# A change to a kernel

A Trainium2 kernel in raw Bass. Each change is traced through the code before it is run; then its result is given, and at the end why.

## The inputs

From the reference program:

~~~python
D_MODEL = 1024
BATCH = 1
SEQ = 256
DEPTH = 1
GRID_W = 64
SSM_HEADS = 16
SSM_HEAD_DIM = 64
SSM_INNER = SSM_HEADS * SSM_HEAD_DIM
SSM_GROUPS = 2
SSM_STATE = 128
SSM_CONV = 5
SSM_CHUNK = 128
CONV_CH = SSM_INNER + 2 * SSM_GROUPS * SSM_STATE
ATTN_HEADS = 8
ATTN_KV_HEADS = 2
ATTN_HEAD_DIM = 128
ATTN_Q_WIDTH = ATTN_HEADS * ATTN_HEAD_DIM
ATTN_KV_WIDTH = ATTN_KV_HEADS * ATTN_HEAD_DIM
ATTN_Q_BLOCK = 128
ROPE_THETA = 10000.0
ROPE_AXIS_DIM = ATTN_HEAD_DIM // 2
N_BRANCHES = 2
Z_END = SSM_INNER
XBC_END = Z_END + CONV_CH
DTF_END = XBC_END + SSM_HEADS
DTB_END = DTF_END + SSM_HEADS
Q_END = DTB_END + ATTN_Q_WIDTH
K_END = Q_END + ATTN_KV_WIDTH
V_END = K_END + ATTN_KV_WIDTH
IN_COLS = V_END + N_BRANCHES * D_MODEL
SPLITS = [Z_END, XBC_END, DTF_END, DTB_END, Q_END, K_END, V_END]
N_EXPERTS = 32
TOP_K = 4
D_EXPERT = D_MODEL
SWIGLU_LIMIT = 7.0
SWIGLU_ALPHA = 1.702
MOE_BLOCK = 128
NORM_EPS = 1e-6
kernel_name = "hybrid_ssd_axial_gqa_moe_encoder"
~~~

The reference program's inputs, by name, type and shape:

~~~text
x: float32 [1, 256, 1024]
g_mix: float32 [1, 1024]
w_in: float32 [1, 1024, 6176]
conv_w: float32 [1, 5, 1536]
conv_b: float32 [1, 1536]
dt_bias_f: float32 [1, 16]
dt_bias_b: float32 [1, 16]
a_log_f: float32 [1, 16]
a_log_b: float32 [1, 16]
d_skip: float32 [1, 16]
g_ssm: float32 [1, 1024]
q_norm_g: float32 [1, 128]
k_norm_g: float32 [1, 128]
w_br_ssm: float32 [1, 1024, 1024]
w_br_attn: float32 [1, 1024, 1024]
w_out: float32 [1, 1024, 1024]
g_ffn: float32 [1, 1024]
w_router: float32 [1, 1024, 32]
b_router: float32 [1, 32]
w_mlp1: float32 [1, 32, 1024, 2048]
b_mlp1: float32 [1, 32, 2048]
w_mlp2: float32 [1, 32, 1024, 1024]
b_mlp2: float32 [1, 32, 1024]
g_final: float32 [1024]
~~~

## The kernel

This version passes the check below. Parts that the changes do not touch are left out, as marked.

~~~python
# ... lines 1 to 3 stand in the diff
F32 = mybir.dt.float32
I32 = mybir.dt.int32
ALU = mybir.AluOpType
ACT = mybir.ActivationFunctionType
AXX = mybir.AxisListType.X
P = 128
D = 1024
SEQ = 256
TT = SEQ // P
KD = D // P
# ... lines 14 to 21 left out
AD = 128
# ... lines 23 to 26 left out
NE = 32
TOPK = 4
DE = D
LIMIT = 7.0
ALPHA = 1.702
EPS = 1e-6
CAP = 64
NPASS = SEQ // CAP
NEG = -1e30
# ... lines 36 to 44 stand in the diff
N_ROWS = R_CW + CONV * XBC_TILES
C_ID, C_LE, C_GE, C_ONE, C_NEGF, C_ZERO, C_NEGB = (P * i for i in range(7))
# ... lines 47 to 53 stand in the diff
    c = np.zeros((P, N_CONST), np.float32)
    c[:, C_ID:C_ID + P] = r[:, None] == r[None, :]
    c[:, C_LE:C_LE + P] = r[:, None] <= r[None, :]
    c[:, C_GE:C_GE + P] = r[:, None] >= r[None, :]
    c[:, C_ONE:C_ONE + P] = 1.0
# ... lines 59 to 64 stand in the diff
    for axis, pos in enumerate((tok // 64, tok % 64)):
        ang = (pos.astype(np.float32)[:, None] * inv).astype(np.float32)
        cos, sin = np.cos(ang).astype(np.float32), np.sin(ang).astype(np.float32)
# ... lines 68 to 71 left out
                c[:, C_SIN + o:C_SIN + o + half] = sign * sin[t * P:(t + 1) * P]
    return c
def encoder_layer(nc, x, g_mix, w_in, conv_w, conv_b, dt_bias_f, dt_bias_b, a_log_f, a_log_b, d_skip,
# ... lines 75 to 87 stand in the diff
        siluz = over[:, 7168:9216].rearrange("p (m l) -> p m l", m=KD)
        b1raw = over[0:NE, 7168:9216]
        qk = over[:, 9216:11776].rearrange("p (t n) -> p t n", t=TT)
        kT = over[:, 11776:12288].rearrange("p (h l) -> p h l", h=KVH)
# ... lines 92 to 97 stand in the diff
        dskr = sb("dskr", [8, 2])
        dske = sb("dske", [8, P])
        b1T = sb("b1T", [P, NE, 16])
# ... lines 101 to 112 left out
        arena = sb("arena", [P, 10000])
# ... lines 114 to 119 left out
        probT = arena[:, 7680:8192].rearrange("p (i q) -> p i q", i=TT)
        ropeb = arena[:, 3584:4096].rearrange("p (t n) -> p t n", t=TT)
        xp = arena[:, 8192:9232].rearrange("p (b m l) -> p b m l", b=2, m=2)
# ... lines 123 to 146 stand in the diff
        over_i = sb("over_i", [P, 1], I32)
        ident = cst[:, C_ID:C_ID + P]
        m_le = cst[:, C_LE:C_LE + P]
# ... lines 150 to 156 stand in the diff
        gfin_in = sem("gfin_in"); out_done = sem("out_done")
        act_step = sem("act_step"); dve_step = sem("dve_step"); pool_step = sem("pool_step")
        moe_dve_step = sem("moe_dve_step")
        dsk_ready = sem("dsk_ready"); prm_ready = sem("prm_ready"); prm_taken = sem("prm_taken")
        xsq_ready = sem("xsq_ready"); xr_ready = sem("xr_ready"); h_ready = sem("h_ready")
        hT_psum = sem("hT_psum"); hT_ready = sem("hT_ready")
        unit_taken = sem("unit_taken")
        xp_ready = sem("xp_ready"); conv_done = sem("conv_done"); silu_done = sem("silu_done")
        dt_psum = sem("dt_psum"); dt_in = sem("dt_in"); dt_exp = sem("dt_exp"); a_ready = sem("a_ready")
        acs_psum = sem("acs_psum"); acsN_ready = sem("acsN_ready"); acsT_psum = sem("acsT_psum")
        acsT_ready = sem("acsT_ready")
        xN_psum = sem("xN_psum"); xN_ready = sem("xN_ready"); cb_psum = sem("cb_psum"); cb_ready = sem("cb_ready")
        qsq_ready = sem("qsq_ready"); qr_ready = sem("qr_ready"); roped_ready = sem("roped_ready")
        qT_psum = sem("qT_psum"); qT_ready = sem("qT_ready")
        seg_psum = sem("seg_psum"); seg_masked = sem("seg_masked"); seg_exp = sem("seg_exp"); g_ready = sem("g_ready")
        sc_psum = sem("sc_psum"); sc_max = sem("sc_max"); sc_exp = sem("sc_exp"); prob_ready = sem("prob_ready")
        probT_psum = sem("probT_psum"); probT_ready = sem("probT_ready")
        o_psum = sem("o_psum"); o_ready = sem("o_ready")
        y_psum = sem("y_psum"); yz_ready = sem("yz_ready"); ysq_ready = sem("ysq_ready"); ysq_added = sem("ysq_added")
        yg_ready = sem("yg_ready")
        gate_ready = sem("gate_ready")
        ssq_psum = sem("ssq_psum"); ssq_ready = sem("ssq_ready"); rB_ready = sem("rB_ready")
        mix_ready = sem("mix_ready"); x1sq_ready = sem("x1sq_ready")
        x1r_ready = sem("x1r_ready"); h2_ready = sem("h2_ready"); h2T_psum = sem("h2T_psum"); h2T_ready = sem("h2T_ready")
# ... lines 181 to 202 stand in the diff
            if n < U_Z:
                return cols(w_in[0], XBC0 + n * UW)
            if n < U_K:
# ... lines 206 to 219 left out
        w1v = w_mlp1[0].rearrange("e (k p) n -> e p k n", p=P)
        w2v = w_mlp2[0].rearrange("e (k p) n -> e p k n", p=P)
        def k_view(s):
            return ring[:, s, :].rearrange("p (k n) -> p k n", k=KD)
        def chain(eng, semaphore, base=0):
            n = [0]
            def link(ins):
                n[0] += 1
                ins.then_inc(semaphore, 1)
                eng.wait_ge(semaphore, base + n[0])
            link.count = n
            return link
        block = ctx.enter_context(nc.Block())
        @block.sync
        def _(sp):
# ... lines 235 to 241 stand in the diff
                    k = 2 * (q - KD)
                    src = w2v[bass.ds(e, 1), :, k:k + 2, :].rearrange("a p k n -> (a p) k n")
                dst = ring[:, s, :] if q < KD else ring[:, s, :].rearrange("p (k n) -> p k n", k=2)
                sp.dma_start(dst, src).then_inc(slot_full[s], 16)
            for n in range(N_MIX):
# ... lines 247 to 264 stand in the diff
            sp.dma_start(out[0, P:SEQ, :], hN[:, 1, :]).then_inc(out_done, 16)
            sp.wait_ge(out_done, 32)
        @block.tensor
        def _(pe):
# ... lines 269 to 272 left out
            nc.tensor.transpose(bank[6][:, N_ROWS:N_ROWS + 8], dske[:, :], ident[0:8, 0:8]).then_inc(prm_ready, 1)
# ... lines 274 to 278 left out
            def to_T(ready, psum_sem):
# ... lines 280 to 442 left out
            for t in range(TT):
                for hf in range(2):
                    nc.tensor.matmul(bank[2 + 2 * t + hf][:, :], wT[:, t * P:(t + 1) * P], b2s[:, hf * 512:(hf + 1) * 512],
                                     start=True, stop=True).then_inc(b2_psum, 1)
# ... lines 447 to 517 stand in the diff
            act.dma_start(xres[:, :, :], x[0].rearrange("(t p) d -> p t d", p=P)).then_inc(x_in, 16)
            act.dma_start(cst[:, :], consts).then_inc(c_in, 16)
            for r, src in ((R_GMIX, g_mix[0].rearrange("(k p) -> k p", p=P)), (R_GSSM, g_ssm[0].rearrange("(k p) -> k p", p=P)),
                           (R_GFFN, g_ffn[0].rearrange("(k p) -> k p", p=P)), (R_CB, conv_b[0].rearrange("(k p) -> k p", p=P)),
                           (R_CW, conv_w[0].rearrange("j (k p) -> (j k) p", p=P))):
                act.dma_start(prm[r:r + src.shape[0], :], src).then_inc(row_in, 16)
# ... lines 524 to 526 left out
            at = 0
            for v in (dt_bias_f, dt_bias_b, a_log_f, a_log_b, b_router, k_norm_g, q_norm_g):
                act.dma_start(vec[:, at:at + v.shape[1]], v[0].partition_broadcast(P)).then_inc(vec_in, 16)
# ... lines 530 to 573 left out
            def qT_copy(v):
                act.wait_ge(qT_psum, v + 1)
                dst = kT if v == 0 else qT[:, 2 * v - 2:2 * v, :]
# ... lines 577 to 592 left out
            def score_exps(h):
# ... lines 594 to 596 left out
                for t in range(TT):
                    last = nc.scalar.activation(prob[:, t, :], bank[4][:, t * 256:(t + 1) * 256], ACT.Exp,
                                                bias=stat[:, 12 + t:13 + t], scale=float(AD) ** -0.5,
# ... lines 600 to 603 left out
            for g in range(8):
                act.wait_ge(unit_done, U_G + g + 1)
                nc.scalar.activation(sig[:, 2 * g:2 * g + 2, :], bank[(U_G + g) % 2][:, :].rearrange("p (m l) -> p m l", m=2),
                                     ACT.Exp, scale=-1.0).then_inc(unit_taken, 1)
# ... lines 608 to 610 left out
                nc.scalar.activation(probT[:, :, :], bank[5][:, :].rearrange("p (i q) -> p i q", i=TT), ACT.Copy).then_inc(probT_ready, 1)
# ... lines 612 to 615 left out
                nc.scalar.activation(qT[:, g, :], bank[6][:, 0:256], ACT.Copy).then_inc(o_ready, 1)
                act.wait_ge(yz_ready, 2 * g + 2)
                if g >= 1:
                    act.wait_ge(ysq_added, g)
                nc.scalar.activation(sqb, xbcT[:, g, :], ACT.Square).then_inc(ysq_ready, 1)
                nc.scalar.activation(xbcT[:, g, :], xbcT[:, g, :], ACT.Copy, scale=prmT[:, R_GSSM + g:R_GSSM + g + 1]).then_inc(yg_ready, 1)
# ... lines 622 to 653 stand in the diff
        def _(pool):
            link = chain(pool, pool_step)
            link(nc.gpsimd.memset(xp, 0.0))
# ... lines 657 to 664 left out
            rsqrt_mean(0, TT, D).then_inc(xr_ready, 1)
# ... lines 666 to 679 left out
        def _(dve):
# ... lines 681 to 695 left out
            for u in range(6):
                dve.wait_ge(unit_taken, U_XBC + u + 1)
                for j in range(CONV):
                    for mm in range(2):
                        m = 2 * u + mm
                        wcol = prmT[:, R_CW + j * XBC_TILES + m:R_CW + j * XBC_TILES + m + 1]
                        src = xp[:, u % 2, mm, j:j + SEQ]
# ... lines 703 to 727 left out
            def rope(v):
# ... lines 729 to 738 left out
                for t in range(TT):
                    cosv = cst[:, C_COS + t * AD:C_COS + (t + 1) * AD].unsqueeze(1).to_broadcast([P, 2, AD])
                    V.tensor_tensor(new[:, t], raw[:, t], cosv, ALU.mult)
                    for hf in range(2):
                        o = hf * 32
                        sn = cst[:, C_SIN + t * AD:C_SIN + (t + 1) * AD].rearrange("p (a c) -> p a c", a=2)[:, :, o:o + 32]
# ... lines 745 to 813 left out
            for u in range(4):
                n = U_BA + u
                dve.wait_ge(unit_done, n + 1)
                V.tensor_tensor(hT[:, 2 * u:2 * u + 2, :], bank[n % 2][:, :].rearrange("p (m l) -> p m l", m=2),
                                sig[:, KD + 2 * u:KD + 2 * u + 2, :], ALU.mult).then_inc(unit_taken, 1)
            dve.wait_ge(unit_taken, U_BS)
            dve.wait_ge(rB_ready, 1)
            for u in range(4):
                n = U_BS + u
                dve.wait_ge(unit_done, n + 1)
                s = sig[:, 2 * u:2 * u + 2, :]
                link(V.tensor_tensor(s, s, rB.unsqueeze(1).to_broadcast([P, 2, SEQ]), ALU.mult))
# ... lines 826 to 840 stand in the diff
            for t in range(TT):
                last = V.max(top8[:, t, :], lgt[:, t, :])
            link(last)
            V.tensor_scalar(stat[:, 26:28], top8[:, :, 0:1].rearrange("p t a -> p (t a)"), -1.0, None, ALU.mult)
            for t in range(TT):
                v4 = top8[:, t, TOPK - 1:TOPK]
                V.tensor_scalar(msk[:, t, :], lgt[:, t, :], v4, None, ALU.is_gt)
# ... lines 848 to 853 stand in the diff
                last = V.tensor_tensor_scan(eqc[:, t, :], eqm[:, t, :], eqm[:, t, :], 0.0, ALU.add, ALU.bypass)
            link(last)
# ... lines 856 to 858 left out
            V.tensor_tensor(msk, msk, eqm, ALU.add).then_inc(w_ready, 1)
# ... lines 860 to 868 left out
            link(V.memset(rankm[:, :, :], -1.0))
            link(V.tensor_tensor(rankm[:, :, 0:NE], bank[7][:, 0:2 * NE].rearrange("p (t e) -> p t e", t=TT), msk, ALU.mult))
# ... lines 871 to 923 stand in the diff
                V.scalar_tensor_tensor(hN[:, t, :], xres[:, t, :], stat[:, 30 + t:31 + t], gfin, ALU.mult, ALU.mult).then_inc(fin_ready, 1)
_INS = ["x", "g_mix", "w_in", "conv_w", "conv_b", "dt_bias_f", "dt_bias_b", "a_log_f", "a_log_b", "d_skip",
# ... lines 926 to 946 left out
~~~

## The check

Each version is built for the chip and then run in the instruction-level simulator with its race detector on. The run must end, and the outputs must be finite and agree with the reference within bounds. A version can fail by a data race, a semaphore race, a deadlock, NaN or inf, wrong values, a read of memory that it has not written, or a refusal by the build. The simulator fills memory that was never written with NaN and refuses most reads of bytes that still belong to an earlier tile. The race detector takes semaphore waits and drains, with what follows from them, as order. Queue order serves between TensorE's matmuls and transposes, except in the row-tile case below; on another engine it does not order a compute instruction's write after an earlier compute instruction's read, whatever the distance. It also counts as data races, when nothing orders them, two engines on one PSUM bank and 32-partition quadrant, reads included; two matmuls from different row tiles of one tiling mode into one bank and quadrant; and two Pool instructions in which different Q7 cores both read or both write the same 16 partitions, the cores being counted from each operand's start partition. A wait on an engine's compute instruction covers its earlier compute instructions. Most reads of SBUF or PSUM bytes last written under another tensor's name are refused, padding included.

## Change 1, to the kernel above

~~~diff
--- before.py
+++ after.py
@@ -1,3 +1,4 @@
+import math
 import concourse.bass as bass
 from concourse import mybir
 from contextlib import ExitStack
@@ -36,9 +37,15 @@
 UW = 256
 UNIT = KD * UW
 RING_MIX = 10
-RING = 16
+RING = 8
 EXP_UNITS = 12
 BODY = 4
+NSPLIT = 4
+DIRECT = (3, 9)
+SPLIT = tuple(q for q in range(EXP_UNITS) if q not in DIRECT)
+SPE = len(SPLIT)
+BF16 = mybir.dt.bfloat16
+F32R = mybir.dt.float32r
 U_XBC, U_Z, U_K, U_Q, U_V, U_G, U_BA, U_BS, U_O = 0, 6, 10, 11, 15, 16, 24, 28, 32
 N_MIX = 36
 R_GMIX, R_GSSM, R_GFFN, R_CB, R_CW = 0, 8, 16, 24, 36
@@ -47,7 +54,9 @@
 C_IOTA = 7 * P
 C_COS = C_IOTA + CAP
 C_SIN = C_COS + TT * AD
-N_CONST = C_SIN + TT * AD
+C_SUM = C_SIN + TT * AD
+N_CONST = C_SUM + CAP
+SLAB = 212000
 def shape_constants():
     import numpy as np
     r = np.arange(P)
@@ -59,6 +68,7 @@
     c[:, C_NEGF:C_NEGF + P] = np.where(r[:, None] > r[None, :], NEG, 0.0)
     c[:, C_NEGB:C_NEGB + P] = np.where(r[:, None] < r[None, :], NEG, 0.0)
     c[:, C_IOTA:C_IOTA + CAP] = np.arange(CAP)[None, :]
+    c[:, C_SUM:C_SUM + CAP] = (r[:, None] % CAP) == np.arange(CAP)[None, :]
     half = AD // 4
     inv = np.float32(10000.0) ** (-np.arange(0, AD // 2, 2, dtype=np.float32) / np.float32(AD // 2))
     tok = np.arange(SEQ)
@@ -75,13 +85,24 @@
                   g_ssm, q_norm_g, k_norm_g, w_br_ssm, w_br_attn, w_out, g_ffn, w_router, b_router,
                   w_mlp1, b_mlp1, w_mlp2, b_mlp2, g_final, consts, out):
     with ExitStack() as ctx:
-        def sb(name, shape, dt=F32):
-            return ctx.enter_context(nc.sbuf_tensor(name, shape, dt))
+        base = -(-nc.sbuf_base // 32) * 32
+        ctx.enter_context(nc.sbuf_tensor("slab", [P, (SLAB + 32) // 4], F32))
+        top = [base]
+        place_of = {}
+        def sb(name, shape, dt=F32, at=None):
+            size = int(math.prod(shape[1:])) * mybir.dt.size(dt)
+            off = top[0] if at is None else at
+            place_of[name] = off
+            if at is None:
+                top[0] += -(-size // 32) * 32
+                assert top[0] <= base + SLAB
+            return nc.alloc_sbuf_tensor_at(name, shape, dt, offset=off)
         def sem(name):
             return ctx.enter_context(nc.semaphore(name))
         bank = [ctx.enter_context(nc.psum_tensor(f"bank{i}", [P, 512], F32)) for i in range(8)]
-        ring = sb("ring", [P, RING, UNIT])
-        over = ring[:, RING_MIX:RING, :].rearrange("p a b -> p (a b)")
+        ring = sb("ring", [P, RING_MIX, UNIT])
+        over = sb("over", [P, 12288])
+        split = sb("split", [P, NSPLIT, 2, UNIT], F32R, at=place_of["ring"] + RING * UNIT * 4)
         sig = over[:, 0:4096].rearrange("p (m l) -> p m l", m=16)
         roped = over[:, 0:2560].rearrange("p (t n) -> p t n", t=TT)
         xbcT = over[:, 4096:7168].rearrange("p (m l) -> p m l", m=XBC_TILES)
@@ -92,6 +113,9 @@
         xres = sb("xres", [P, TT, D])
         hN = sb("hN", [P, TT, D])
         hT = sb("hT", [P, KD, SEQ])
+        xs = sb("xs", [P, KD, P], F32R, at=place_of["hN"])
+        as_ = sb("as", [P, KD, P], F32R, at=place_of["hN"] + KD * P * 4)
+        hb3 = sb("hb3", [P, TT, D], BF16, at=place_of["hT"])
         cst = sb("cst", [P, N_CONST])
         prm = sb("prm", [P, P])
         prmT = sb("prmT", [P, N_ROWS + 8])
@@ -123,24 +147,27 @@
         sqacc = arena[:, 9232:9488]
         sqb = arena[:, 9488:9744]
         rB = arena[:, 9744:10000]
-        slotP = arena[:, 0:256].rearrange("p (b t s) -> p b t s", b=2, t=TT)
-        slotW = arena[:, 256:768].rearrange("p (b t e s) -> p b t e s", b=2, t=TT, e=2)
-        xT = arena[:, 768:1792].rearrange("p (b k s) -> p b k s", b=2, k=KD)
-        ga = arena[:, 1792:2304]
-        ub = arena[:, 2304:2816]
-        sg = arena[:, 2816:3328]
-        actT = arena[:, 3328:4352].rearrange("p (b k s) -> p b k s", b=2, k=KD)
-        yTs = arena[:, 4352:5376].rearrange("p (k e s) -> p k e s", k=KD, e=2)
-        ys = arena[:, 5376:6400]
-        slotWT = arena[:, 7696:7952]
-        gfin = arena[:, 6400:7424]
-        b2s = arena[0:NE, 5376:6400]
-        wT = arena[0:NE, 7952:8208]
-        msk = arena[:, 7424:7488].rearrange("p (t e) -> p t e", t=TT)
-        lgt = arena[:, 7488:7552].rearrange("p (t e) -> p t e", t=TT)
-        top8 = arena[:, 7552:7568].rearrange("p (t e) -> p t e", t=TT)
-        eqm = arena[:, 7568:7632].rearrange("p (t e) -> p t e", t=TT)
-        eqc = arena[:, 7632:7696].rearrange("p (t e) -> p t e", t=TT)
+        slotW = arena[:, 0:512].rearrange("p (b t s) -> p b t s", b=2, t=TT)
+        x32 = arena[:, 512:1024].rearrange("p (k s) -> p k s", k=KD)
+        ga = arena[:, 1024:1536]
+        ub = arena[:, 1536:2048]
+        act32 = ub.rearrange("p (k s) -> p k s", k=KD)
+        wT = arena[0:NE, 1024:1280]
+        sg = arena[:, 2048:2560]
+        hs = arena[:, 2560:4608]
+        ysb = arena[:, 4608:5632]
+        b2s = arena[0:NE, 4608:5632]
+        slotWT = arena[:, 5632:5888]
+        gfin = arena[:, 5888:6912]
+        msk = arena[:, 6912:6976].rearrange("p (t e) -> p t e", t=TT)
+        lgt = arena[:, 6976:7040].rearrange("p (t e) -> p t e", t=TT)
+        top8 = arena[:, 7040:7056].rearrange("p (t e) -> p t e", t=TT)
+        eqm = arena[:, 7056:7120].rearrange("p (t e) -> p t e", t=TT)
+        eqc = arena[:, 7120:7184].rearrange("p (t e) -> p t e", t=TT)
+        hb1 = sb("hb1", [P, TT, D], BF16, at=place_of["arena"] + 4 * 7184)
+        hb2 = sb("hb2", [P, TT, D], BF16, at=place_of["arena"] + 4 * (7184 + 1024))
+        hb = (hb1, hb2, hb3)
+        slotP = sb("slotP", [P, 2, TT, CAP], BF16, at=place_of["arena"] + 4 * (7184 + 2048))
         rankm = sb("rankm", [P, TT, NE + 1])
         wtok = sb("wtok", [P, TT, NE + 1])
         cnt = sb("cnt", [P, 2])
@@ -150,7 +177,8 @@
         m_ge = cst[:, C_GE:C_GE + P]
         ones = cst[:, C_ONE:C_ONE + P]
         iota = cst[:, C_IOTA:C_IOTA + CAP]
-        slot_full = [sem(f"slot_full{i}") for i in range(RING)]
+        sum_id = cst[:, C_SUM:C_SUM + CAP]
+        slot_full = [sem(f"slot_full{i}") for i in range(RING_MIX)]
         unit_done = sem("unit_done")
         c_in = sem("c_in"); x_in = sem("x_in"); row_in = sem("row_in"); b1_in = sem("b1_in")
         vec_in = sem("vec_in"); dsk_in = sem("dsk_in"); wdt_in = sem("wdt_in"); late_in = sem("late_in")
@@ -181,22 +209,34 @@
         lg_psum = sem("lg_psum"); lmax_ready = sem("lmax_ready"); lexp_ready = sem("lexp_ready")
         w_ready = sem("w_ready"); wT_psum = sem("wT_psum"); wT_ready = sem("wT_ready")
         b2_psum = sem("b2_psum"); route_ready = sem("route_ready")
-        p_ready = sem("p_ready"); x_psum = sem("x_psum"); xT_ready = sem("xT_ready")
+        p_ready = sem("p_ready"); x_psum = sem("x_psum"); xs_ready = sem("xs_ready")
         ga_ready = sem("ga_ready"); sg_ready = sem("sg_ready"); actT_ready = sem("actT_ready")
-        yTs_ready = sem("yTs_ready"); pw_psum = sem("pw_psum"); pw_ready = sem("pw_ready")
-        yt_psum = sem("yt_psum"); ys_ready = sem("ys_ready"); c_psum = sem("c_psum"); c_added = sem("c_added")
-        fsq_ready = sem("fsq_ready"); fr_ready = sem("fr_ready"); fin_ready = sem("fin_ready")
+        hi_ready = sem("hi_ready"); lo_ready = sem("lo_ready"); hs_ready = sem("hs_ready"); t_psum = sem("t_psum"); pw_psum = sem("pw_psum"); pw_ready = sem("pw_ready")
+        hb_ready = sem("hb_ready"); res_ready = sem("res_ready"); ys_ready = sem("ys_ready"); c_psum = sem("c_psum"); c_added = sem("c_added")
+        over_full = sem("over_full"); over_place = sem("over_place"); over_x = sem("over_x"); over_xr = sem("over_xr")
+        over_h = sem("over_h"); over_ga = sem("over_ga"); over_sg = sem("over_sg"); over_act = sem("over_act")
+        over_y = sem("over_y"); over_ys = sem("over_ys"); over_c = sem("over_c"); over_added = sem("over_added")
+        over_step = sem("over_step")
+        fsq_ready = sem("fsq_ready"); fr_ready = sem("fr_ready"); fin_ready = sem("fin_ready"); sum_done = sem("sum_done")
         def mix_slot(n):
             return n % RING_MIX
-        def moe_slot(j):
-            return (j + N_MIX) % RING_MIX if j < RING_MIX else j
+        def moe_slot(u):
+            return (u + 6) % RING
         def mix_full(eng, n):
             eng.wait_ge(slot_full[mix_slot(n)], 16 * (n // RING_MIX + 1))
         def mix_loads(s):
             return len([n for n in range(N_MIX) if mix_slot(n) == s])
         def moe_full(eng, i, u):
-            s = moe_slot(u % RING)
+            s = moe_slot(u)
             eng.wait_ge(slot_full[s], 16 * (mix_loads(s) + u // RING + 1) + i * (16 * BODY * EXP_UNITS // RING))
+        def unit_used(eng, i, u):
+            eng.wait_ge(unit_done, i * (BODY * EXP_UNITS) + (N_MIX + u + 1))
+        def split_at(c, n):
+            return c * EXP_UNITS + SPLIT[n], c * SPE + n
+        def buffer_free(eng, i, c, n):
+            r = c * SPE + n - NSPLIT
+            c0, n0 = r // SPE, r % SPE
+            unit_used(eng, i, c0 * EXP_UNITS + SPLIT[n0])
         def cols(w, c0):
             return w.rearrange("(k p) n -> p k n", p=P)[:, :, c0:c0 + UW]
         def mix_src(n):
@@ -235,7 +275,7 @@
             def load_moe(i, u):
                 e = i * BODY + u // EXP_UNITS
                 q = u % EXP_UNITS
-                s = moe_slot(u % RING)
+                s = moe_slot(u)
                 if q < KD:
                     src = w1v[bass.ds(e, 1), :, q, :].rearrange("a p n -> (a p) n")
                 else:
@@ -247,18 +287,44 @@
                 if n >= RING_MIX:
                     sp.wait_ge(unit_done, n - RING_MIX + 1)
                 sp.dma_start(k_view(mix_slot(n)), mix_src(n)).then_inc(slot_full[mix_slot(n)], 16)
+            def slot_free(i, u):
+                v = u - RING
+                c, q = v // EXP_UNITS, v % EXP_UNITS
+                if q in DIRECT:
+                    unit_used(sp, i, v)
+                else:
+                    sp.wait_ge(lo_ready, i * (BODY * SPE) + (c * SPE + SPLIT.index(q) + 1))
             for u in range(BODY * EXP_UNITS):
-                if u < RING_MIX:
-                    sp.wait_ge(unit_done, N_MIX - RING_MIX + u + 1)
-                elif u == RING_MIX:
-                    sp.wait_ge(mix_ready, 4)
-                elif u >= RING:
-                    sp.wait_ge(unit_done, N_MIX + u - RING + 1)
+                if u < RING:
+                    last_mix = max(n for n in range(N_MIX) if mix_slot(n) == moe_slot(u))
+                    sp.wait_ge(unit_done, last_mix + 1)
+                else:
+                    slot_free(0, u)
                 load_moe(0, u)
             with sp.Fori(1, NE // BODY) as i:
                 for u in range(BODY * EXP_UNITS):
-                    sp.wait_ge(unit_done, i * (BODY * EXP_UNITS) + (N_MIX + u - RING + 1))
+                    slot_free(i, u)
                     load_moe(i, u)
+            sp.wait_ge(route_ready, 1)
+            again = sp.value_load(over_i[0:1, 0:1], min_val=0, max_val=1)
+            with sp.If(again > 0):
+                with sp.Fori(0, NE) as e:
+                    for r in range(NPASS - 1):
+                        for q in range(EXP_UNITS):
+                            if q == 0 and r == 0:
+                                sp.wait_ge(over_y, e * (NPASS - 1) + 1)
+                            elif q == 0:
+                                sp.wait_ge(over_y, e * (NPASS - 1) + (r + 1))
+                            if q == KD:
+                                sp.wait_ge(over_h, e * (NPASS - 1) + (r + 1))
+                            if q < KD:
+                                src = w1v[bass.ds(e, 1), :, q, :].rearrange("a p n -> (a p) n")
+                                dst = ring[:, q, :]
+                            else:
+                                k = 2 * (q - KD)
+                                src = w2v[bass.ds(e, 1), :, k:k + 2, :].rearrange("a p k n -> (a p) k n")
+                                dst = ring[:, q - KD, :].rearrange("p (k n) -> p k n", k=2)
+                            sp.dma_start(dst, src).then_inc(over_full, 16)
             sp.wait_ge(fin_ready, 1)
             sp.dma_start(out[0, 0:P, :], hN[:, 0, :]).then_inc(out_done, 16)
             sp.wait_ge(fin_ready, 2)
@@ -447,71 +513,115 @@
             def gather(par):
                 for k in range(KD):
                     for t in range(TT):
-                        last = nc.tensor.matmul(bank[2][:, k * CAP:(k + 1) * CAP], hN[:, t, k * P:(k + 1) * P],
-                                                slotP[:, par, t, :], start=(k == 0 and t == 0),
-                                                stop=(k == KD - 1 and t == TT - 1), skip_group_check=True)
-                last.then_inc(x_psum, 1)
-            def mlp1(par, k, w):
-                for m in range(16):
-                    last = nc.tensor.matmul(bank[m // 8][:, (m % 8) * CAP:(m % 8 + 1) * CAP], w[:, m * P:(m + 1) * P],
-                                            xT[:, par, k, :], start=(k == 0 and m % 8 == 0),
-                                            stop=(k == KD - 1 and m % 8 == 7), skip_group_check=True)
+                        for part in (2, 1, 0):
+                            last = nc.tensor.matmul(bank[6][:, k * CAP:(k + 1) * CAP], hb[part][:, t, k * P:(k + 1) * P],
+                                                    slotP[:, par, t, :], start=(t == 0 and part == 2),
+                                                    stop=(t == TT - 1 and part == 0))
                 return last
-            def mlp2(par, k, w):
-                for m in range(KD):
-                    last = nc.tensor.matmul(bank[3][:, m * CAP:(m + 1) * CAP], w[:, m * P:(m + 1) * P],
-                                            actT[:, par, k, :], start=(k == 0 and m == 0),
-                                            stop=(k == KD - 1 and m == KD - 1), skip_group_check=True)
+            def slot_transposes(par):
+                for t in range(TT):
+                    last = nc.tensor.transpose(bank[7][:, t * P:(t + 1) * P], slotW[:, par, t, :], ident)
                 return last
-            def slot_transposes(pb):
-                for t in range(TT):
-                    last = nc.tensor.transpose(bank[7][:, t * P:(t + 1) * P],
-                                               slotW[:, pb, t, :, :].rearrange("p e s -> p (e s)"), ident)
-                last.then_inc(pw_psum, 1)
-            def y_transposes():
-                for k in range(KD):
-                    last = nc.tensor.transpose(bank[4 + k // 4][:, (k % 4) * P:(k % 4 + 1) * P],
-                                               yTs[:, k, :, :].rearrange("p e s -> p (e s)"), ident)
-                last.then_inc(yt_psum, 1)
-            def combine(q):
-                nc.tensor.matmul(bank[6 + q % 2][:, :], slotWT[:, (q // 2) * P:(q // 2 + 1) * P],
-                                 ys[:, (q % 2) * 512:(q % 2 + 1) * 512], start=True, stop=True).then_inc(c_psum, 1)
+            def combine(q, rows):
+                return nc.tensor.matmul(bank[q][:, :], slotWT[0:rows, (q // 2) * P:(q // 2 + 1) * P],
+                                        ysb[0:rows, (q % 2) * 512:(q % 2 + 1) * 512], start=True, stop=True)
+            def layer_unit(i, c, q, tokens, tokens32, banks, first, last_k):
+                u = c * EXP_UNITS + q
+                nb = len(banks)
+                tiles = UNIT // (512 * nb)
+                k0 = q if tiles == 1 else 2 * (q - KD)
+                if q in DIRECT:
+                    moe_full(pe, i, u)
+                    w = ring[:, moe_slot(u), :]
+                    for a in range(tiles):
+                        for n, b in enumerate(banks):
+                            o = (a * nb + n) * 512
+                            last = nc.tensor.matmul(bank[b][0:CAP, :], tokens32[:, k0 + a, :], w[:, o:o + 512],
+                                                    start=False, stop=False, skip_group_check=True)
+                else:
+                    _, sn = split_at(c, SPLIT.index(q))
+                    for part, ready in ((0, hi_ready), (1, lo_ready)):
+                        pe.wait_ge(ready, i * (BODY * SPE) + (sn + 1))
+                        for a in range(tiles):
+                            for n, b in enumerate(banks):
+                                o = (a * nb + n) * 512
+                                last = nc.tensor.matmul(
+                                    bank[b][:, :], tokens[:, k0 + a, :], split[:, sn % NSPLIT, part, o:o + 512],
+                                    start=(q == first and a == 0 and part == 0),
+                                    stop=(q == last_k and a == tiles - 1 and part == 1), skip_group_check=True)
+                last.then_inc(unit_done, 1)
+            def sum_transposed(n):
+                for m in range(4 * n, 4 * n + 4):
+                    last = nc.tensor.matmul(bank[4 + m // 8][:, (m % 8) * CAP:(m % 8 + 1) * CAP], hs[:, m * P:(m + 1) * P],
+                                            sum_id, start=True, stop=True)
+                return last
+            def expert(i, c, final):
+                e = i * BODY + c
+                pe.wait_ge(xs_ready, e + 1)
+                pe.wait_ge(c_added, e * 4 + 1)
+                for q in range(KD):
+                    layer_unit(i, c, q, xs, x32, (0, 1, 2, 3), 0, KD - 1)
+                if not final:
+                    pe.wait_ge(p_ready, e + 2)
+                    gather((c + 1) % 2).then_inc(x_psum, 1)
+                for n in range(4):
+                    pe.wait_ge(hs_ready, e * 4 + (n + 1))
+                    last = sum_transposed(n)
+                last.then_inc(t_psum, 1)
+                pe.wait_ge(ys_ready, e + 1)
+                for q in range(4):
+                    last = combine(q, P)
+                last.then_inc(c_psum, 1)
+                slot_transposes(c % 2).then_inc(pw_psum, 1)
+                pe.wait_ge(actT_ready, e + 1)
+                for q in range(KD, EXP_UNITS):
+                    layer_unit(i, c, q, as_, act32, (4, 5), KD, EXP_UNITS - 1)
             pe.wait_ge(p_ready, 1)
+            pe.wait_ge(hb_ready, 3)
+            gather(0).then_inc(x_psum, 1)
+            with pe.Fori(0, NE // BODY - 1) as i:
+                for c in range(BODY):
+                    expert(i, c, False)
+            for c in range(BODY):
+                expert(NE // BODY - 1, c, c == BODY - 1)
+            pe.wait_ge(ys_ready, 1 + NE)
+            pe.wait_ge(pw_ready, NE)
+            pe.wait_ge(c_added, 4 * NE + 1)
+            for q in range(4):
+                last = combine(q, P)
+            last.then_inc(c_psum, 1)
             pe.wait_ge(route_ready, 1)
-            gather(0)
-            with pe.Fori(0, NE // BODY) as i:
-                for c in range(BODY):
-                    e = i * BODY + c
-                    par = c % 2
-                    pe.wait_ge(xT_ready, e + 1)
-                    for k in range(KD):
-                        u = c * EXP_UNITS + k
-                        moe_full(pe, i, u)
-                        last = mlp1(par, k, ring[:, moe_slot(u % RING), :])
-                        last.then_inc(unit_done, 1)
-                    pe.wait_ge(p_ready, e + 2)
-                    gather((c + 1) % 2)
-                    pe.wait_ge(actT_ready, e + 1)
-                    if par == 1:
-                        pe.wait_ge(yTs_ready, e)
-                    for kk in range(4):
-                        u = c * EXP_UNITS + KD + kk
-                        moe_full(pe, i, u)
-                        w = ring[:, moe_slot(u % RING), :].rearrange("p (k n) -> p k n", k=2)
-                        mlp2(par, 2 * kk, w[:, 0, :])
-                        last = mlp2(par, 2 * kk + 1, w[:, 1, :])
-                        last.then_inc(unit_done, 1)
-                    if par == 1:
-                        pair = i * 2 + c // 2
-                        slot_transposes(c // 2)
-                        pe.wait_ge(yTs_ready, e + 1)
-                        y_transposes()
-                        pe.wait_ge(pw_ready, pair + 1)
-                        pe.wait_ge(ys_ready, pair + 1)
+            again = pe.value_load(over_i[0:1, 0:1], min_val=0, max_val=1)
+            with pe.If(again > 0):
+                pe.wait_ge(c_added, 4 * NE + 5)
+                nc.tensor.transpose(bank[7][:, 0:P], slotW[:, 0, 0, :], ident).then_inc(over_y, 1)
+                with pe.Fori(0, NE) as e:
+                    for r in range(NPASS - 1):
+                        n = e * (NPASS - 1) + (r + 1)
+                        pe.wait_ge(over_place, n)
+                        gather(0)
+                        slot_transposes(0).then_inc(over_x, 1)
+                        pe.wait_ge(over_xr, n)
+                        pe.wait_ge(over_full, n * (16 * EXP_UNITS) - 16 * (EXP_UNITS - KD))
+                        for k in range(KD):
+                            for m in range(16):
+                                last = nc.tensor.matmul(bank[4 + m // 8][:, (m % 8) * CAP:(m % 8 + 1) * CAP],
+                                                        ring[:, k, m * P:(m + 1) * P], x32[:, k, :],
+                                                        start=(k == 0 and m % 8 == 0), stop=(k == KD - 1 and m % 8 == 7),
+                                                        skip_group_check=True)
+                        last.then_inc(over_h, 1)
+                        pe.wait_ge(over_act, n)
+                        pe.wait_ge(over_full, n * (16 * EXP_UNITS))
+                        for k in range(KD):
+                            for hf in range(2):
+                                o = (k % 2) * D + hf * 512
+                                last = nc.tensor.matmul(bank[hf][0:CAP, :], act32[:, k, :], ring[:, k // 2, o:o + 512],
+                                                        start=(k == 0), stop=(k == KD - 1))
+                        last.then_inc(over_y, 1)
+                        pe.wait_ge(over_ys, n)
                         for q in range(4):
-                            if q >= 2:
-                                pe.wait_ge(c_added, pair * 4 + q - 1)
-                            combine(q)
+                            last = combine(q, CAP)
+                        last.then_inc(over_c, 1)
         @block.scalar
         def _(act):
             link = chain(act, act_step)
@@ -622,32 +732,76 @@
             act.dma_start(b2s, b_mlp2[0]).then_inc(late_in, 16)
             act.wait_ge(ssq_psum, 1)
             nc.scalar.activation(rB, bank[7][:, 256:512], ACT.Copy, bias=EPS, scale=1.0 / D).then_inc(ssq_ready, 1)
+            def hi_split(i, c, n):
+                u, sn = split_at(c, n)
+                moe_full(act, i, u)
+                nc.scalar.activation(split[:, sn % NSPLIT, 0, :], ring[:, moe_slot(u), :], ACT.Copy).then_inc(hi_ready, 1)
+            act.wait_ge(unit_done, U_O)
+            act.wait_ge(mix_ready, 4)
+            for n in range(NSPLIT):
+                hi_split(0, 0, n)
             act.wait_ge(unit_taken, N_MIX)
             for t in range(TT):
                 nc.scalar.activation(hN[:, t, :], xres[:, t, :], ACT.Square, accum_out=stat[:, 20 + t:21 + t]).then_inc(x1sq_ready, 1)
+            act.wait_ge(h2_ready, 2)
+            nc.scalar.activation(hb1[:, :, :], hN[:, :, :], ACT.Copy).then_inc(hb_ready, 1)
+            act.wait_ge(res_ready, 1)
+            nc.scalar.activation(hb2[:, :, :], hs, ACT.Copy).then_inc(hb_ready, 1)
             act.wait_ge(lmax_ready, 1)
             for t in range(TT):
                 last = nc.scalar.activation(lgt[:, t, :], lgt[:, t, :], ACT.Exp, bias=stat[:, 26 + t:27 + t])
             last.then_inc(lexp_ready, 1)
+            act.wait_ge(res_ready, 2)
             act.wait_ge(wT_psum, 1)
             nc.scalar.activation(wT[:, :], bank[0][0:NE, 0:SEQ], ACT.Copy).then_inc(wT_ready, 1)
             act.wait_ge(wT_ready, 1)
             act.dma_start(gfin, g_final.partition_broadcast(P)).then_inc(gfin_in, 16)
-            with act.Fori(0, NE // BODY) as i:
+            act.wait_ge(b2_psum, 4)
+            nc.scalar.activation(hb3[:, :, :], hs, ACT.Copy).then_inc(hb_ready, 1)
+            def expert(i, c, final):
+                e = i * BODY + c
+                for n in range(NSPLIT, SPE):
+                    buffer_free(act, i, c, n)
+                    hi_split(i, c, n)
+                unit_used(act, i, c * EXP_UNITS + KD - 1)
+                for n in range(4):
+                    nc.scalar.activation(hs[:, n * 512:(n + 1) * 512], bank[n][:, :], ACT.Copy).then_inc(hs_ready, 1)
+                if not final:
+                    buffer_free(act, i, c + 1, 0)
+                    hi_split(i, c + 1, 0)
+                act.wait_ge(ga_ready, e + 1)
+                nc.scalar.activation(sg, ga, ACT.Sigmoid, scale=ALPHA).then_inc(sg_ready, 1)
+                act.wait_ge(pw_psum, e + 1)
+                nc.scalar.activation(slotWT, bank[7][:, 0:256], ACT.Copy).then_inc(pw_ready, 1)
+                if not final:
+                    for n in (1, 2):
+                        buffer_free(act, i, c + 1, n)
+                        hi_split(i, c + 1, n)
+                unit_used(act, i, c * EXP_UNITS + EXP_UNITS - 1)
+                nc.scalar.activation(ysb[:, 0:512], bank[4][:, :], ACT.Copy)
+                nc.scalar.activation(ysb[:, 512:1024], bank[5][:, :], ACT.Copy).then_inc(ys_ready, 1)
+                if not final:
+                    buffer_free(act, i, c + 1, 3)
+                    hi_split(i, c + 1, 3)
+            with act.Fori(0, NE // BODY - 1) as i:
                 for c in range(BODY):
-                    e = i * BODY + c
-                    act.wait_ge(ga_ready, e + 1)
-                    nc.scalar.activation(sg, ga, ACT.Sigmoid, scale=ALPHA).then_inc(sg_ready, 1)
-                    act.wait_ge(unit_done, e * EXP_UNITS + (N_MIX + EXP_UNITS))
-                    nc.scalar.activation(yTs[:, :, c % 2, :], bank[3][:, :].rearrange("p (k s) -> p k s", k=KD), ACT.Copy).then_inc(yTs_ready, 1)
-                    if c % 2 == 1:
-                        pair = i * 2 + c // 2
-                        act.wait_ge(pw_psum, pair + 1)
-                        nc.scalar.activation(slotWT, bank[7][:, 0:256], ACT.Copy).then_inc(pw_ready, 1)
-                        act.wait_ge(yt_psum, pair + 1)
-                        nc.scalar.activation(ys[:, 0:512], bank[4][:, :], ACT.Copy)
-                        nc.scalar.activation(ys[:, 512:1024], bank[5][:, :], ACT.Copy).then_inc(ys_ready, 1)
-            act.wait_ge(c_added, 2 * NE)
+                    expert(i, c, False)
+            for c in range(BODY):
+                expert(NE // BODY - 1, c, c == BODY - 1)
+            act.wait_ge(route_ready, 1)
+            again = act.value_load(over_i[0:1, 0:1], min_val=0, max_val=1)
+            with act.If(again > 0):
+                with act.Fori(0, NE) as e:
+                    for r in range(NPASS - 1):
+                        n = e * (NPASS - 1) + (r + 1)
+                        act.wait_ge(over_x, n)
+                        nc.scalar.activation(slotWT, bank[7][:, 0:256], ACT.Copy)
+                        act.wait_ge(over_ga, n)
+                        nc.scalar.activation(sg, ga, ACT.Sigmoid, scale=ALPHA).then_inc(over_sg, 1)
+                        act.wait_ge(over_y, n + 1)
+                        nc.scalar.activation(ysb[0:CAP, 0:512], bank[0][0:CAP, :], ACT.Copy)
+                        nc.scalar.activation(ysb[0:CAP, 512:1024], bank[1][0:CAP, :], ACT.Copy).then_inc(over_ys, 1)
+            act.wait_ge(sum_done, 1)
             for t in range(TT):
                 nc.scalar.activation(hN[:, t, :], xres[:, t, :], ACT.Square, accum_out=stat[:, 30 + t:31 + t]).then_inc(fsq_ready, 1)
         @block.gpsimd
@@ -826,15 +980,24 @@
                 V.tensor_tensor(s, s, bank[n % 2][:, :].rearrange("p (m l) -> p m l", m=2), ALU.mult).then_inc(unit_taken, 1)
                 dve.wait_ge(unit_taken, n + 1)
                 V.tensor_tensor(hT[:, 2 * u:2 * u + 2, :], hT[:, 2 * u:2 * u + 2, :], s, ALU.add).then_inc(mix_ready, 1)
+            def lo_split(i, c, n):
+                u, sn = split_at(c, n)
+                dve.wait_ge(hi_ready, i * (BODY * SPE) + (sn + 1))
+                V.tensor_tensor(split[:, sn % NSPLIT, 1, :], ring[:, moe_slot(u), :],
+                                split[:, sn % NSPLIT, 0, :].bitcast(F32), ALU.subtract).then_inc(lo_ready, 1)
             for u in range(4):
                 n = U_O + u
                 dve.wait_ge(unit_done, n + 1)
-                xs = xres[:, :, u * UW:(u + 1) * UW]
-                V.tensor_tensor(xs, xs, bank[n % 2][:, :].rearrange("p (t c) -> p t c", t=TT), ALU.add).then_inc(unit_taken, 1)
+                x_ = xres[:, :, u * UW:(u + 1) * UW]
+                V.tensor_tensor(x_, x_, bank[n % 2][:, :].rearrange("p (t c) -> p t c", t=TT), ALU.add).then_inc(unit_taken, 1)
+                lo_split(0, 0, u)
             dve.wait_ge(x1r_ready, 1)
             for t in range(TT):
                 V.tensor_scalar(hN[:, t, :], xres[:, t, :], stat[:, 20 + t:21 + t], None, ALU.mult).then_inc(h2_ready, 1)
             scaled_T(h2T_psum, h2T_ready, R_GFFN)
+            hs3 = hs.rearrange("p (t d) -> p t d", t=TT)
+            dve.wait_ge(hb_ready, 1)
+            V.tensor_tensor(hs3, hN[:, :, :], hb1[:, :, :], ALU.subtract).then_inc(res_ready, 1)
             dve.wait_ge(lg_psum, 1)
             link(V.tensor_tensor(lgt, bank[6][:, 0:64].rearrange("p (t e) -> p t e", t=TT),
                                  brt_b.unsqueeze(1).to_broadcast([P, TT, NE]), ALU.add))
@@ -848,6 +1011,8 @@
                 last = V.tensor_scalar(eqm[:, t, :], lgt[:, t, :], v4, None, ALU.is_equal)
             last.then_inc(lmax_ready, 1)
             dve.wait_ge(lmax_ready, 1)
+            dve.wait_ge(hb_ready, 2)
+            V.tensor_tensor(hs3, hs3, hb2[:, :, :], ALU.subtract).then_inc(res_ready, 1)
             link(V.tensor_reduce(stat[:, 28:30], msk, AXX, ALU.add))
             V.tensor_scalar(stat[:, 28:30], stat[:, 28:30], -1.0, float(TOPK), ALU.mult, ALU.add)
             for t in range(TT):
@@ -871,53 +1036,105 @@
             link(V.tensor_scalar(rankm[:, :, 0:NE], rankm[:, :, 0:NE], -1.0, None, ALU.add))
             link(V.tensor_reduce(cnt[:, 0:1], bank[7][:, 2 * NE:3 * NE], AXX, ALU.max))
             link(V.tensor_scalar(cnt[:, 1:2], cnt[:, 0:1], float(CAP), None, ALU.is_gt))
-            link(V.tensor_copy(over_i[:, :], cnt[:, 1:2]))
-            def place(e, c):
+            V.tensor_copy(over_i[:, :], cnt[:, 1:2]).then_inc(route_ready, 1)
+            V.memset(slotWT, 0.0)
+            def place(e, c, shift=0):
                 for t in range(TT):
                     rk = rankm[:, t, bass.ds(e, 1)]
+                    wk = wtok[:, t, bass.ds(e, 1)]
+                    if shift:
+                        link2(V.tensor_scalar(eqc[:, t, 0:1], rk, -float(shift), None, ALU.add))
+                        rk = eqc[:, t, 0:1]
                     V.tensor_scalar(slotP[:, c % 2, t, :], iota, rk, None, ALU.is_equal)
-                    last = V.tensor_scalar(slotW[:, c // 2 % 2, t, c % 2, :], iota, rk, wtok[:, t, bass.ds(e, 1)], ALU.is_equal, ALU.mult)
-                last.then_inc(p_ready, 1)
-            def expert_in(par):
-                V.tensor_tensor(xT[:, par, :, :], bank[2][:, :].rearrange("p (k s) -> p k s", k=KD),
-                                prmT[:, R_GFFN:R_GFFN + KD].unsqueeze(2).to_broadcast([P, KD, CAP]), ALU.mult).then_inc(xT_ready, 1)
+                    V.tensor_scalar(slotW[:, c % 2, t, 0:CAP], iota, rk, wk, ALU.is_equal, ALU.mult)
+                    last = V.tensor_scalar(slotW[:, c % 2, t, CAP:P], iota, rk, wk, ALU.is_equal, ALU.mult)
+                return last
+            def tokens_in():
+                return V.tensor_tensor(x32, bank[6][:, :].rearrange("p (k s) -> p k s", k=KD),
+                                       prmT[:, R_GFFN:R_GFFN + KD].unsqueeze(2).to_broadcast([P, KD, CAP]), ALU.mult)
+            def hi_lo(step, src, dst):
+                step(V.tensor_copy(dst[:, :, 0:CAP], src))
+                return V.tensor_tensor(dst[:, :, CAP:P], src, dst[:, :, 0:CAP].bitcast(F32), ALU.subtract)
+            def gate_up(step, e, ga_sem):
+                bias = b1T[:, bass.ds(e, 1), :].rearrange("p a m -> p (a m)")
+                V.tensor_tensor(ga.rearrange("p (m s) -> p m s", m=KD), bank[4][:, :].rearrange("p (m s) -> p m s", m=KD),
+                                bias[:, 0:KD].unsqueeze(2).to_broadcast([P, KD, CAP]), ALU.add)
+                step(V.tensor_tensor(ub.rearrange("p (m s) -> p m s", m=KD), bank[5][:, :].rearrange("p (m s) -> p m s", m=KD),
+                                     bias[:, KD:2 * KD].unsqueeze(2).to_broadcast([P, KD, CAP]), ALU.add))
+                V.tensor_scalar(ga, ga, LIMIT, None, ALU.min).then_inc(ga_sem, 1)
+                step(V.tensor_scalar(ub, ub, LIMIT, -LIMIT, ALU.min, ALU.max))
+                step(V.scalar_tensor_tensor(ub, ub, 1.0, ga, ALU.add, ALU.mult))
             for q in range(4):
                 dve.wait_ge(b2_psum, q + 1)
-                xs = xres[:, q // 2, (q % 2) * 512:(q % 2 + 1) * 512]
-                last = V.tensor_tensor(xs, xs, bank[2 + q][:, :], ALU.add)
-            last.then_inc(route_ready, 1)
+                x_ = xres[:, q // 2, (q % 2) * 512:(q % 2 + 1) * 512]
+                last = V.tensor_tensor(x_, x_, bank[2 + q][:, :], ALU.add)
+            last.then_inc(c_added, 1)
+            dve.wait_ge(c_added, 1)
+            V.memset(ysb, 0.0).then_inc(ys_ready, 1)
+            place(0, 0).then_inc(p_ready, 1)
+            dve.wait_ge(x_psum, 1)
+            link(tokens_in())
+            hi_lo(link, x32, xs).then_inc(xs_ready, 1)
+            def expert(i, c, final):
+                e = i * BODY + c
+                step = chain(dve, moe_dve_step, e * LINKS - (2 if final else 0))
+                if not final:
+                    place(e + 1, c + 1).then_inc(p_ready, 1)
+                for n in range(NSPLIT, SPE):
+                    lo_split(i, c, n)
+                if not final:
+                    dve.wait_ge(x_psum, e + 2)
+                    step(tokens_in())
+                    hi_lo(step, x32, xs).then_inc(xs_ready, 1)
+                else:
+                    step.count[0] = 2
+                dve.wait_ge(t_psum, e + 1)
+                gate_up(step, e, ga_ready)
+                dve.wait_ge(sg_ready, e + 1)
+                step(V.tensor_tensor(ub, ub, sg, ALU.mult))
+                hi_lo(step, act32, as_).then_inc(actT_ready, 1)
+                if not final:
+                    lo_split(i, c + 1, 0)
+                dve.wait_ge(c_psum, e + 1)
+                add_sums(c_added)
+                if not final:
+                    for n in range(1, NSPLIT):
+                        lo_split(i, c + 1, n)
+                assert step.count[0] == LINKS
+            def add_sums(added):
+                for q in range(4):
+                    x_ = xres[:, q // 2, (q % 2) * 512:(q % 2 + 1) * 512]
+                    V.tensor_tensor(x_, x_, bank[q][:, :], ALU.add).then_inc(added, 1)
+            LINKS = 7
+            with dve.Fori(0, NE // BODY - 1) as i:
+                for c in range(BODY):
+                    expert(i, c, False)
+            for c in range(BODY - 1):
+                expert(NE // BODY - 1, c, False)
+            expert(NE // BODY - 1, BODY - 1, True)
+            dve.wait_ge(c_psum, NE + 1)
+            add_sums(c_added)
+            dve.wait_ge(c_added, 4 * NE + 5)
+            OSTEPS = TT + 3
             dve.wait_ge(route_ready, 1)
-            place(0, 0)
-            dve.wait_ge(x_psum, 1)
-            expert_in(0)
-            LINKS = 3 * BODY
-            with dve.Fori(0, NE // BODY) as i:
-                step = chain(dve, moe_dve_step, i * LINKS)
-                for c in range(BODY):
-                    e = i * BODY + c
-                    par = c % 2
-                    V_b1 = b1T[:, bass.ds(e, 1), :].rearrange("p a m -> p (a m)")
-                    place(e + 1, c + 1)
-                    dve.wait_ge(unit_done, e * EXP_UNITS + (N_MIX + KD))
-                    V.tensor_tensor(ga.rearrange("p (m s) -> p m s", m=KD), bank[0][:, :].rearrange("p (m s) -> p m s", m=KD),
-                                    V_b1[:, 0:KD].unsqueeze(2).to_broadcast([P, KD, CAP]), ALU.add)
-                    step(V.tensor_tensor(ub.rearrange("p (m s) -> p m s", m=KD), bank[1][:, :].rearrange("p (m s) -> p m s", m=KD),
-                                         V_b1[:, KD:2 * KD].unsqueeze(2).to_broadcast([P, KD, CAP]), ALU.add))
-                    V.tensor_scalar(ga, ga, LIMIT, None, ALU.min).then_inc(ga_ready, 1)
-                    step(V.tensor_scalar(ub, ub, LIMIT, -LIMIT, ALU.min, ALU.max))
-                    dve.wait_ge(ga_ready, e + 1)
-                    step(V.scalar_tensor_tensor(ub, ub, 1.0, ga, ALU.add, ALU.mult))
-                    dve.wait_ge(sg_ready, e + 1)
-                    V.tensor_tensor(actT[:, par, :, :].rearrange("p k s -> p (k s)"), ub, sg, ALU.mult).then_inc(actT_ready, 1)
-                    dve.wait_ge(x_psum, e + 2)
-                    expert_in((c + 1) % 2)
-                    if par == 1:
-                        pair = i * 2 + c // 2
-                        for q in range(4):
-                            dve.wait_ge(c_psum, pair * 4 + q + 1)
-                            xs = xres[:, q // 2, (q % 2) * 512:(q % 2 + 1) * 512]
-                            V.tensor_tensor(xs, xs, bank[6 + q % 2][:, :], ALU.add).then_inc(c_added, 1)
-                assert step.count[0] == LINKS
+            again = dve.value_load(over_i[0:1, 0:1], min_val=0, max_val=1)
+            with dve.If(again > 0):
+                with dve.Fori(0, NE) as e:
+                    for r in range(NPASS - 1):
+                        n = e * (NPASS - 1) + (r + 1)
+                        link2 = chain(dve, over_step, e * (OSTEPS * (NPASS - 1)) + r * OSTEPS)
+                        place(e, 0, (r + 1) * CAP).then_inc(over_place, 1)
+                        dve.wait_ge(over_x, n)
+                        tokens_in().then_inc(over_xr, 1)
+                        dve.wait_ge(over_h, n)
+                        gate_up(link2, e, over_ga)
+                        dve.wait_ge(over_sg, n)
+                        V.tensor_tensor(ub, ub, sg, ALU.mult).then_inc(over_act, 1)
+                        dve.wait_ge(over_c, n)
+                        add_sums(over_added)
+                        dve.wait_ge(over_added, n * 4)
+                        assert link2.count[0] == OSTEPS
+            V.tensor_copy(cnt[:, 0:1], cnt[:, 0:1]).then_inc(sum_done, 1)
             dve.wait_ge(fr_ready, 1)
             dve.wait_ge(gfin_in, 16)
             for t in range(TT):
~~~

### Trace

1. Hunks in order.
- Constants: `RING` 16→8, `NSPLIT=4`, `DIRECT=(3,9)`, `SPE=10`, and a `C_SUM` block in `cst`.
- Allocation: one slab with tensors placed in it. `split` overlays ring slots 8, 9 and `over`; `xs`/`as` overlay `hN`; `hb3` overlays `hT`; `hb1`, `hb2`, `slotP` overlay `arena`.
- Semaphores and index helpers; SP slot release and an overflow branch.
- PE: bf16 gather in bank 6, layer 1 in banks 0-3, transposed sums and layer 2 in banks 4-5, combine in banks 0-3, slot transposes in bank 7.
- ACT: high splits, `hs`, `ysb`, `slotWT`. DVE: low splits, residuals, `xs`, `as_`, sums.
- The final norm waits on `sum_done`.

2. Overlay sizes. `split` is 4·2·2048 = 16384 floats; ring slots 8 and 9 give 4096 and `over` 12288, an exact fit. `hb1` takes arena floats 7184-8207, `hb2` 8208-9231, `slotP` 9232-9359, all below 10000. `xs` and `as` take 1024 floats each, all of `hN`. Growth is 64 floats of `cst` plus alignment. The total cannot be formed, since some allocations are left out.

3. When is `split` first written? ACT waits `unit_done` ≥ 32 and `mix_ready` ≥ 4. The last mix units in slots 8 and 9 are 28 and 29, so both are consumed. `mix_ready` 4 covers DVE's reads of `sig`; units up to 31 cover PE's. The early start is ordered.

4. Ring slots. `moe_slot(u)=(u+6)%8` sends u=0..7 to 6,7,0..5. Their last mix units are 26,27,30..35, so SP waits 27,28,31..36. Full counts: u=0 in slot 6 waits 16·(3+0+1)=64; u=2 in slot 0 waits 16·5=80. A body adds 96 per slot, 48/8 loads of 16. For c=3 the look-ahead u=48 gives slot 6 and 16·(3+6+1)=160, equal to the next body's u=0.

5. Ring refill. u=8 waits `lo_ready` 1; u=11 has v=3, direct, and waits PE's unit 3. At i=1, u=0, v=-8 becomes c=-1, q=4, hence 40-10+4=34, which is index 3 of the previous body's last expert. Low follows high through `hi_ready`, so both readers are done.

6. Split buffers. n=4 reuses n=0's buffer after unit q=0; n=9 reuses n=5's after q=6. For the next expert, n=0..3 wait on units 7,8,10,11. PE waits both `hi_ready` and `lo_ready` before completing a unit, so PE's reads and DVE's read of the high half precede the overwrite.

7. Do these form a cycle? ACT splits through n=9 before evacuating `hs`; that needs loads up to u=11, which needs only PE unit 3. DVE's low splits precede `x_psum`, and PE reaches the gather with n=4..6 ready. ACT produces next n=0 after unit 7, then sigmoid and `slotWT`; PE's layer 2 already has n=7..9. Next n=1..3 follow layer 2. The final expert omits look-ahead on all three engines. No cycle.

8. Layer arithmetic. Layer 1 has one K tile per unit and four 512-column banks; layer 2 has two K tiles and two banks, k0=2·(q-8). The first high matmul in each bank starts it over all 128 partitions. Direct q=3 and q=9 use fp32 tokens on rows 0-63 with `start=False`, adding after q=0 or q=8 set the bits. `sum_id` adds row s and s+64; duplicated `slotW` halves do the same in combine.

9. Gather. Each k starts once at t=0, part=2. A later start clears has-written bits over the bank, but the Trainium skill's page on PSUM states data remain; no earlier k accumulates again. The three bf16 residual parts are complete before `hb_ready` 3.

10. Residual staging. DVE writes `hs3` after `hb_ready` 1; ACT reads it after `res_ready` 1; DVE overwrites after `hb_ready` 2; ACT makes `hb3` after `res_ready` 2 and `b2_psum` 4. The first expert's `hs` write follows a PE unit gated by `hb_ready` 3. `hb2` has a 3-D output and `hs` a 2-D input of the same 2048 elements; whether the builder demands matching shapes is not printed.

11. Could `place(e+1)` overwrite `slotW` while PE transposes the same parity? `c_psum` is incremented before `slot_transposes`, so it alone is insufficient. DVE then performs `lo_split(i,c+1,1)`, waiting on a high split that ACT issues after `act.wait_ge(pw_psum, e + 1)`. That chain closes the race.

12. PSUM reuse. PE enters expert e after `c_added` 4e+1, releasing banks 0-3. `hs_ready` covers ACT's earlier `ysb` reads of banks 4-5; `actT_ready` covers DVE's. `xs_ready` releases bank 6. Bank 7 is read by ACT before the next `hs_ready`.

13. DVE links: tokens and copy 2, `gate_up` 3, multiply 1, final copy 1, total 7. The final expert starts counting at 2 with base 217-2, so its first wait is 218, the actual count. The final combine waits `ys_ready` 33, `pw_ready` 32, `c_added` 129; DVE waits for 133 afterwards. The initial combine reads DVE-zeroed `slotWT` and `ysb` under `ys_ready` 1.

14. Overflow branch. PE, after `c_added` 133, transposes `slotW[:, 0, 0, :]`; DVE's first shifted `place` writes those bytes after only its own `c_added` and `route_ready`. Nothing orders them, a data race if the branch runs. Does it run? The passing version computes `over_i`, but its printed expert code gathers only ranks below 64 and makes no second pass. An expert above 64 would have dropped contributions there. The check's data therefore most likely leave `again` zero. A fallback in the left-out tail would alter that.

15. Other legality. DMA touches no PSUM, Pool gains no PSUM operand, `split`, `xs`, `as_` are written as F32R by ACT or DVE before PE reads them, and narrow bf16 outputs lie in SBUF. `sum_done` covers DVE's last sums; later `hN` reads follow fresh writes under that name.

16. Weighing: the overflow race is real but probably unreached; the hidden space total and the differing shapes leave some build risk. The riskiest executed access is the `slotW` rewrite, closed by `act.wait_ge(pw_psum, e + 1)` followed by `hi_ready`. The forecast is a pass.

Verdict before the run: it passes the check (chance of passing: 70 in 100).

### Result

The version passed the check.

## Why change 1 passed

A near version deadlocked:

~~~text
DeadlockException: Deadlock detected!
simulate(): machine quiescent with 45 timeline(s) still parked — deadlock:
  core 0 I-170: parked on SemWait { wait: SyncWait { sync_type: semaphore, id: 110, ant_name: Some("unit_done"), wait_mode: sem_ge_imm, wait_value: Some(40), wait_reg: None }, receive_overhead_ns: 0 }
  core 0 I-1795: parked on SemWait { wait: SyncWait { sync_type: semaphore, id: 201, ant_name: Some("hb_ready"), wait_mode: sem_ge_imm, wait_value: Some(4), wait_reg: None }, receive_overhead_ns: 29 }
~~~

From that version to this one:

~~~diff
--- before.py
+++ after.py
@@ -578,5 +578,5 @@
                     layer_unit(i, c, q, as_, act32, (4, 5), KD, EXP_UNITS - 1)
             pe.wait_ge(p_ready, 1)
-            pe.wait_ge(hb_ready, 4)
+            pe.wait_ge(hb_ready, 3)
             gather(0).then_inc(x_psum, 1)
             with pe.Fori(0, NE // BODY - 1) as i:
~~~

The easy place to break is the start of the expert phase. The PE gather reads all of `hb`, so it must wait for every `hb_ready` increment and no more. ACT makes exactly three, on the writes of `hb1`, `hb2` and `hb3`, each outside any loop. `pe.wait_ge(hb_ready, 3)` is therefore reachable, and it orders the bf16 gather after all three residual parts.

The near version waits for 4, a value that no printed line can produce. Its message shows I-1795 parked on `hb_ready` 4, and the only printed wait for that value is PE's `pe.wait_ge(hb_ready, 4)`. PE then never reaches `gather(0)` or any expert unit. I-170 is parked on `unit_done` 40. That matches SP loading u=11: v=3 is in `DIRECT`, so `unit_used` asks for 0+36+3+1 = 40, the completion of PE's unit 3. SP is a consequence, not the source.

The three parts are themselves reachable. DVE's `res_ready` 1 and 2 release `hb2` and the later `wT` and `hb3` steps, and `b2_psum` 4 comes from PE matmuls issued ahead of this wait.

The deciding rule comes from the code, and the message confirms it: a wait must not exceed the increments that can occur before it.

On a chip. No chip run of this version is shown, and a pass in the simulator leaves that open.

The trace in hindsight. The forecast was right. Steps 9 and 10 carry the `hb_ready` chain, with the right value 3 and the releases through `res_ready` and `b2_psum`; no step counts the three increments outright. Step 11 correctly closes `slotW` reuse.

Step 7 is false in "Next n=1..3 follow layer 2": n=1 waits on q=8 and n=2 on q=10, both inside layer 2; only n=3 waits on q=11.

Step 2 omits the printed slab reservation, 212000+32 = 212032 bytes per partition. The build settles its space doubt and step 10's shape doubt.

Step 14's unordered pair stands in the passing version, and its branch being skipped was a guess that leaned on left-out lines and unseen data. The pass settles that the branch did not execute: run, the pair would have been a data race.

To carry over. When a change stages an operand in parts under one semaphore, count the increments reachable before the consumer's wait and compare them with its value: a smaller value can admit an unfinished part, and a larger one parks the consumer and everything that waits on it.
